# A change to a kernel

A Trainium2 kernel in raw Bass. Each change is traced through the code before it is run; then its result is given, and at the end why.

## The inputs

From the reference program:

~~~python
D_MODEL = 2048
BATCH = 1
SEQ = 256
DEPTH = 2
N_MIXERS = 2
N_POOL_LAYERS = (DEPTH + 1) // 2
N_ATTN_LAYERS = DEPTH // 2
EPS = 1e-6
POOL_WINDOWS = (2, 4, 8, 16)
N_POOL_GROUPS = 4
POOL_GROUP_DIM = D_MODEL // N_POOL_GROUPS
POOL_IN = 2 * D_MODEL
N_HEADS = 16
HEAD_DIM = D_MODEL // N_HEADS
ATTN_WIDTH = N_HEADS * HEAD_DIM
ROT_DIM = HEAD_DIM // 4
IDX_HEADS = 16
IDX_DIM = 64
IDX_ROT = IDX_DIM // 4
ROPE_THETA = 500000.0
TOP_K_MAX = 256
Q_BLOCK = 128
ATTN_SPLITS = (ATTN_WIDTH, 2 * ATTN_WIDTH, 3 * ATTN_WIDTH, 4 * ATTN_WIDTH,
               4 * ATTN_WIDTH + IDX_HEADS * IDX_DIM,
               4 * ATTN_WIDTH + IDX_HEADS * IDX_DIM + IDX_DIM)
ATTN_IN = 4 * ATTN_WIDTH + IDX_HEADS * IDX_DIM + IDX_DIM + IDX_HEADS
DEPTH_2 = 1
M_HEADS = 4
M_HEAD_DIM = 256
M_WIDTH = M_HEADS * M_HEAD_DIM
M_CHUNK = 128
CONV_WIDTH = 4
A_HEADS = 8
A_HEAD_DIM = 128
A_WIDTH = A_HEADS * A_HEAD_DIM
MOBA_BLOCK = 256
MOBA_TOPK = 3
ROPE_THETA_2 = 10000.0
D_FF = 4 * D_MODEL
def setup_inputs(seed=0):
    out = dict(first_inputs(seed))
    for name, value in second_inputs(seed + 1).items():
        if name != "x":
            out[name + "_2"] = value
    return out
def setup_inputs(seed=0):
    import zlib
    import numpy as np
    out = dict(_drawn_inputs(seed))
    spreads = {}
    factors = {'norm_g': 4.995, 'conv_b_2': 8.0, 'i_bias_2': 64.0}
    for name, (base, spread) in spreads.items():
        noise = np.random.default_rng([zlib.crc32(name.encode()), seed]).standard_normal(out[name].shape)
        drawn = base * np.exp(spread * noise) if base else spread * noise
        out[name] = __import__('jax').numpy.asarray(drawn.astype(out[name].dtype))
    for name, factor in factors.items():
        out[name] = (out[name] * factor).astype(out[name].dtype)
    return out
~~~

## The kernel

This version passes the check below. Parts that the changes do not touch are left out, as marked.

~~~python
from contextlib import ExitStack, contextmanager
import concourse.bass as bass
import numpy as np
from concourse import mybir
F32 = mybir.dt.float32
F32R = mybir.dt.float32r
I32 = mybir.dt.int32
ALU = mybir.AluOpType
ACT = mybir.ActivationFunctionType
P = 128
S = 256
NT = S // P
D = 2048
KC = D // P
NBLK = 512
KPC = 2
CPB = KC // KPC
RAW = 8
SPL = 4
AHEAD = 3
EPS = 1e-6
HD = 128
# ... lines 23 to 34 left out
C_ID, C_TRI, C_CUM, C_ONE, C_FRQ = 0, 128, 512, 640, 768
FRQ1, FRQI, FRQ2 = 16, 8, 64
C_ALL = C_FRQ + FRQ1 + FRQI + FRQ2
# ... lines 38 to 51 left out
RIDE = {u: 2 * KC + 2 * KC * (u - 2) for u in RIDERS.values()}
JOBS, SPLITS = {}, {}
def _jobs():
    n = s = 0
    for name, jobs, split in (
        ("norm0", 4, True), ("pool_v", 4, True), ("group", 4, True), ("norm1", 4, True), ("idx_q", 2, False),
# ... lines 58 to 74 left out
class Chain:
    def __init__(self, eng, sem):
        self.eng, self.sem, self.n, self.off = eng, sem, 0, 0
    def __call__(self, ins):
        ins.then_inc(self.sem, 1)
# ... lines 80 to 89 left out
def build(nc, x, c, positions, norm_g, mod_w, mod_b, pool_w_in, pool_w_grp, pool_scale, pool_w_out, attn_w_in,
# ... lines 91 to 93 left out
    with ExitStack() as ctx:
# ... lines 95 to 101 left out
        xa_hi, xa_lo = sb("xa_hi", [P, KC, S], F32R), sb("xa_lo", [P, KC, S], F32R)
        xb_hi, xb_lo = sb("xb_hi", [P, KC, S], F32R), sb("xb_lo", [P, KC, S], F32R)
        XA, XB = (xa_hi, xa_lo), (xb_hi, xb_lo)
        T = sb("T", [P, 4, 2 * D])
# ... lines 106 to 112 left out
        vec3 = sb("vec3", [P, 2 * KC])
# ... lines 114 to 116 left out
        csil = sb("csil", [P, KC])
        scl = sb("scl", [P, 2, KC])
        idx_w = sb("idx_w", [P, NT, IDX_HEADS])
        ifb = sb("ifb", [P, 8])
        small = sb("small", [P, 12, 8])
# ... lines 122 to 130 left out
        ps = ctx.enter_context(nc.psum_tensor("ps", [P, 8, 512], F32))
        ident, tri, cum = con[:, C_ID:C_ID + P], con[:, C_TRI:C_TRI + CAUS], con[:, C_CUM:C_CUM + P]
        ones, freqs = con[:, C_ONE:C_ONE + P], con[:, C_FRQ:C_ALL]
        def tok(i, cols=D, at=0):
            return T[:, i, at:at + NT * cols].rearrange("p (t n) -> p t n", t=NT)
        def feat(i, n=KC):
# ... lines 137 to 142 left out
        mod_acc = [sum_first[:, 0], sum_first[:, 1], wide[:], T[:, 0, 0:D], T[:, 0, D:2 * D], wide[:]]
# ... lines 144 to 158 left out
        gate_i, gate_u, gate_f, gate_w, cum_f, m_max, m_nmax, m_floor, m_e = (
            small[:, i, :].rearrange("p (t h) -> p t h", t=NT) for i in range(9))
        r_mix, r_ffn, r_out = (small[:, 11, 2 * i:2 * i + 2] for i in range(3))
        C_, G0, G1, PSC, MIXP, FFNP, CVB, MLN = (vec1[:, 16 * i:16 * i + 16] for i in range(8))
# ... lines 163 to 169 left out
        dve_step, act_step = sem("dve_step"), sem("act_step")
# ... lines 171 to 176 left out
        mod_sum, sum_taken, row_ready, row_stored = sem("mod_sum"), sem("sum_taken"), sem("row_ready"), sem("row_stored")
# ... lines 178 to 182 left out
        scl_ready, picked, qi_ready = sem("scl_ready"), sem("picked"), sem("qi_ready")
# ... lines 184 to 215 left out
        block = ctx.enter_context(nc.Block())
        @block.sync
        def _(sp):
            def load(src, b, j, B, first=False, cols=NBLK):
                if not first:
                    sp.wait_ge(lo_ready, B * CPB + (j + 1 - RAW))
                sp.dma_start(raw[:, j, :, 0:cols], src(b, j)).then_inc(landed[j], 16)
            def load_phase(name, cols=NBLK):
                B0, _, n = PHASES[name]
                src, u = SOURCES[name], RIDERS.get(name)
                for j in range(CPB):
# ... lines 227 to 236 stand in the diff
                            load(src, b, j, b + B0, cols=cols)
                            if u:
                                ride(u, b, j)
            sp.dma_start(con[:], consts).then_inc(in_landed, 16)
            for v, row, n, src in (
                (0, 0, 16, c[0]), (0, 16, 16, norm_g[0]), (0, 32, 16, norm_g[1]), (0, 48, 16, pool_scale[0]),
                (0, 64, 16, norm_mix_pre_2[0]), (0, 80, 16, norm_ffn_pre_2[0]), (0, 96, 16, conv_b_2[0]),
                (0, 112, 8, mlstm_norm_2[0]), (1, 0, 16, conv_w_2[0, 0]), (1, 16, 16, conv_w_2[0, 1]),
                (1, 32, 16, conv_w_2[0, 2]), (1, 48, 16, conv_w_2[0, 3]),
            ):
                sp.dma_start(stage[row:row + n, v, 0:P], src.rearrange("(r n) -> r n", n=P)).then_inc(vec_landed, 16)
            with nc.allow_non_contiguous_dma(reason="a position to a partition"):
                for i, pos in enumerate((positions, positions_2)):
                    sp.dma_start(posi[:, i, :], pos[0].rearrange("(t p) -> p t", p=P)).then_inc(in_landed, 16)
            for i, bias in enumerate((i_bias_2, f_bias_2)):
                sp.dma_start(ifb[:, 4 * i:4 * i + 4], bias[0:1, :].to_broadcast([P, 4])).then_inc(in_landed, 16)
            sp.dma_start(T0[:], x[0].rearrange("(t p) n -> p t n", p=P)).then_inc(x_landed, 16)
            mws = [mod_w[i].rearrange("(k p) (u n) -> p u k n", p=P, n=D) for i in range(2)]
            for u in range(2):
                for k in range(KC):
                    if u or k >= 4:
                        sp.wait_ge(mod_used, u * KC + k - 3)
                    sp.dma_start(mod_raw[:, k % 4, :], mws[0][:, u, k, :]).then_inc(mod_landed[k % 4], 16)
            def ride(u, b, j, first=False):
                if not first:
                    sp.wait_ge(mod_used, b * CPB + (RIDE[u] + j - 3))
                sp.dma_start(ride_raw[:, j % 4:j % 4 + 1, :],
                             mws[u // 3][:, u % 3, bass.ds(b * 4 + j // 2, 1), j % 2 * 1024:j % 2 * 1024 + 1024]
                             ).then_inc(ride_landed[j % 4], 16)
# ... lines 266 to 288 left out
            with sp.Fori(0, 3) as i:
# ... lines 290 to 294 left out
            for i in range(2 * NT):
                t, c0 = i % 2, i // 2 * (D // 2)
                sp.wait_ge(out_done, i + 1)
                sp.dma_start(out[0, t * P:(t + 1) * P, c0:c0 + D // 2], T3[:, t, c0:c0 + D // 2]
                             ).then_inc(out_stored, 16)
            sp.wait_ge(out_stored, 16 * 2 * NT)
        @block.gpsimd
        def _(pool):
# ... lines 303 to 306 left out
            def clear(u):
                nc.gpsimd.memset(mod_acc[u], 0.0).then_inc(acc_zero, 1)
# ... lines 309 to 311 left out
                pool.dma_start(mod_acc[u][0:1, :], mod_b[u // 3:u // 3 + 1, u % 3 * D:u % 3 * D + D]
# ... lines 313 to 315 left out
            pool.wait_ge(mod_used, 2 * KC)
            pool.dma_start(amat[:], windows).then_inc(amat_landed, 16)
            pool.wait_ge(tp_ready, JOBS["norm0"] + 4)
# ... lines 319 to 345 left out
        def _(act):
            step = Chain(act, act_step)
            def hi(B, o, cols=NBLK):
                lap = B + o // CPB
                act.wait_ge(landed[o % RAW], lap * 16 + 16)
                if not (isinstance(B, int) and B == 0 and o < SPL):
                    act.wait_ge(w_used, lap * CPB + (o % CPB + 1 - SPL))
                nc.scalar.copy(w_hi[:, o % SPL, :, 0:cols], raw[:, o % RAW, :, 0:cols]).then_inc(hi_ready, 1)
            def evac(dst, A, done, func=ACT.Copy, scale=None):
                act.wait_ge(w_used, done)
                if scale is not None:
                    for t in range(NT):
                        ins = nc.scalar.activation(dst[:, t, :], ps[:, bass.ds((A % 2) * 2 + t, 1), :]
                                                   .rearrange("p a n -> p (a n)"), func, scale=scale[:, t:t + 1])
                    ins.then_inc(acc_free, 1)
# ... lines 361 to 371 left out
            def blk(B, hooks=None, last=False, cols=NBLK):
                if hooks and AHEAD - 1 in hooks:
                    hooks[AHEAD - 1]()
                for o in range(AHEAD, CPB if last else CPB + AHEAD):
                    hi(B, o, cols if o < CPB else NBLK)
# ... lines 377 to 388 left out
            def root(i, n):
                act.wait_ge(ms_ready, i + 1)
                nc.scalar.activation(rs[:, 0:n], t8[:, 0:n], ACT.Sqrt).then_inc(root_ready, 1)
            def square(k, src, dst, junk):
                nc.scalar.activation(junk, src, ACT.Square, accum_out=dst).then_inc(sq_part, 1)
                act.wait_ge(sq_part, k + 1)
            def squares(k, b, junk, *srcs):
                for i, src in enumerate(srcs):
                    for t in range(NT):
                        square(k + (i * NT + t), src[:, t, :], ms_part[:, i, t, bass.ds(b, 1)], junk)
            def quarter(src, b):
                return src[:, :, bass.ds(b * NBLK, NBLK)]
            junk_a, junk_b = (X[1][:, 0:2, :].rearrange("p f t -> p (f t)") for X in (XA, XB))
            def feed(name, X, scale=None, shift=None):
                def group(g):
                    buf = (tmp[:], stage_f)[g % 2]
# ... lines 405 to 412 stand in the diff
                        for f in range(4):
                            ins = nc.scalar.activation(
                                buf[:, f, :], ps[:, p0 + f // 2, f % 2 * S:f % 2 * S + S], ACT.Identity,
                                bias=shift[:, 4 * g + f:4 * g + f + 1], scale=scale[:, 4 * g + f:4 * g + f + 1])
                        ins.then_inc(tp_evac, 1)
# ... lines 418 to 425 stand in the diff
            nc.scalar.activation(rot[:], rot[:], ACT.Sin).then_inc(rot_ready, 1)
            act.wait_ge(x_landed, 16)
# ... lines 428 to 435 stand in the diff
                evac(stage[:], A, B * CPB + CPB)
            pool_job = splits("pool_v", XB)
# ... lines 438 to 444 stand in the diff
            for o in range(AHEAD, CPB + AHEAD):
                hi(B0, o)
                if o in (4, 6, 8, 10):
                    g = (o - 4) // 2
                    act.wait_ge(tp_ready, jg + g)
                    evac(stage[:], A0 + g, B0 * CPB + 2 * g + 2)
                if o in (7, 9):
                    split(jg + (o - 7) // 2, sg + (o - 7) // 2, XA, (o - 7) // 2, tmp[:])
            def to_residual(name, job):
                def each(b, B, A):
                    act.wait_ge(tp_ready, job)
                    if COMBINED[name] or not isinstance(b, int):
# ... lines 457 to 462 stand in the diff
            phase("pool_out", to_residual("pool_out", JOBS["group"] + 4), pool_squares, at=4,
                  first={2: lambda: split(jg + 2, sg + 2, XA, 2, tmp[:]), 6: lambda: split(jg + 3, sg + 3, XA, 3, tmp[:])})
            pool_squares(3)
            root(1, NT)
            def to_stage(name, norm=None, scale=None):
                def each(b, B, A):
                    act.wait_ge(tp_ready, b + JOBS[name])
                    if norm:
                        act.wait_ge(x_ready, SPLITS[norm] + 4)
                    evac(stage[:], A, B * CPB + CPB, scale=scale)
                return each
            phase("idx_q", to_stage("idx_q", "norm1"), first=feed("norm1", XB, scl[:, 1, :], vec3[:, 16:32]))
            narrow("idx_kw", 80, JOBS["idx_kw"])
            def index_relu(b):
                act.wait_ge(staged, b + STAGED["qk"])
                for i in range(2):
                    act.wait_ge(sc_ready, b * 2 + (i + 1))
                    nc.scalar.activation(probs[:, i, :], ps[:, 6 + i, 0:CAUS], ACT.Relu).then_inc(relu_ready, 1)
            to_qk = to_stage("qk")
            B0, A0, n = PHASES["qk"]
            with act.Fori(0, n) as b:
                blk(b + B0, {8: lambda: index_relu(b)})
# ... lines 485 to 491 stand in the diff
            phase("gate", lambda b, B, A: evac(T3[:, :, bass.ds(b * NBLK, NBLK)], A, B * CPB + CPB, ACT.Silu))
            act.wait_ge(picked, 1)
            def copy_probs(h, i):
                act.wait_ge(pt_ready, h + 1)
                if i >= 2 or h >= DSA_HEADS:
                    act.wait_ge(pv_ready, h - 1)
                nc.scalar.copy(probs_t[:, i % 2, :], ps[:, 6 + i % 2, 0:CAUS]).then_inc(pt_copied, 1)
            def attention(h0, e0, heads, name, g0):
                for i in range(heads + 3):
                    if i < heads:
                        act.wait_ge(masked, h0 + i + 1)
                        for t, (a, z) in enumerate(((0, P), (P, CAUS))):
                            last = nc.scalar.activation(
                                probs[:, i % 2, a:z], probs[:, i % 2, a:z], ACT.Exp, bias=nmx[:, i % 2, t:t + 1],
                                scale=HD ** -0.5, accum_out=den[:, i % 4, t:t + 1])
# ... lines 507 to 530 left out
            phase("m_qk", to_stage("m_qk", scale=r_mix), conv_silu, at=9,
# ... lines 532 to 540 left out
            def decays():
# ... lines 542 to 545 left out
                nc.scalar.activation(m_floor, m_floor, ACT.Exp, scale=-1.0).then_inc(g_act, 1)
            B0, A0, n = PHASES["m_v"]
            act.wait_ge(res_done, 1)
            for b, hooks in enumerate(({3: forget_exp, 4: forget_log}, {9: decays})):
                blk(B0 + b, hooks)
                evac(m_v[:, :, b * NBLK:(b + 1) * NBLK], A0 + b, (B0 + b) * CPB + CPB, scale=r_mix)
# ... lines 552 to 563 left out
            phase("a_qk", to_stage("a_qk", scale=r_mix), first={4: mlstm_split(0), 6: mlstm_split(1)})
            phase("a_v", lambda b, B, A: evac(a_v[:, :, bass.ds(b * NBLK, NBLK)], A, B * CPB + CPB, scale=r_mix))
# ... lines 566 to 570 left out
            B0, A0, n = PHASES["branch"]
            def branch(b, first=False):
                B, A = b + B0, b * 2 + A0
                for o in range(AHEAD, CPB + AHEAD):
                    hi(B, o)
                    if o == 6:
                        if not first:
                            split(b + (JOBS["branch"] - 1), b + (SPLITS["branch"] - 1), XB, b - 1, tmp[:])
                        act.wait_ge(tp_ready, b + JOBS["branch"])
                        evac(stage[:], A, B * CPB + 4)
                act.wait_ge(x_ready, b + SPLITS["branch"])
                evac(tmp_t, A + 1, B * CPB + 8)
# ... lines 583 to 588 stand in the diff
                squares(b * NT + SQ["mix_out"], b, junk_a, quarter(T2, b))
            phase("mix_out", mix_out,
                  first={6: lambda: split(JOBS["branch"] + 3, SPLITS["branch"] + 3, XB, 3, tmp[:])})
            root(5, NT)
            for i in range(2 * NT):
                act.wait_ge(sum_ready, i + 1)
                t, c0 = i % 2, i // 2 * (D // 2)
                square(SQ["norm3"] + i, T3[:, t, c0:c0 + D // 2], ms_part[:, 1, t, i // 2:i // 2 + 1],
                       xa_lo[:, 0:4, :].rearrange("p f t -> p (f t)"))
            J, X0, C0 = JOBS["ffn"], SPLITS["ffn"], COMBINED["ffn"]
            def up(e, half, B, A, after=None):
                for h in range(2):
# ... lines 601 to 623 left out
                        split(e * 2 + (J + 3), e * 2 + (X0 + 3), XB, 2 * (1 - half) + 1, tmp[:])
                    take(0)
                blk(B, {6: mid, 10: lambda: take(1)})
                blk(B + 1, {6: lambda: take(2), 10: lambda: take(3)}, last=last)
                if last:
                    take(3)
            up(0, 0, FB, FA, after="norm")
            up(1, 1, FB + 2, FA + 2, after="up")
            dn(0, 0, FB + 4, FA + 4)
            with act.Fori(0, 3) as i:
                up(i * 2 + 2, 0, i * 8 + (FB + 6), i * 12 + (FA + 8))
# ... lines 635 to 640 stand in the diff
        @block.vector
        def _(dve):
            step = Chain(dve, dve_step)
            tt, ts, stt = nc.vector.tensor_tensor, nc.vector.tensor_scalar, nc.vector.scalar_tensor_tensor
            def lo(B, o, cols=NBLK):
                dve.wait_ge(hi_ready, (B + o // CPB) * CPB + (o % CPB + 1))
                part = slice(0, cols)
                tt(w_lo[:, o % SPL, :, part], raw[:, o % RAW, :, part], w_hi[:, o % SPL, :, part].bitcast(F32),
                   ALU.subtract).then_inc(lo_ready, 1)
            def blk(B, hooks=None, last=False, cols=NBLK, ride=None, b=None, ride_to=CPB + AHEAD):
                if hooks and AHEAD - 1 in hooks:
                    hooks[AHEAD - 1]()
                for o in range(AHEAD, CPB if last else CPB + AHEAD):
                    lo(B, o, cols if o < CPB else NBLK)
                    if ride and o < ride_to:
                        rider(ride, b, o)
                    if hooks and o in hooks:
                        hooks[o]()
            def phase(name, each=None, out=None, low=None, per=0, first=None):
                B0, A0, n = PHASES[name]
                u = RIDERS.get(name)
                if u and name != "pool_v":
                    for o in range(AHEAD):
                        rider(u, 0, o)
                blk(B0, first, ride=u, b=0)
                if each:
                    each(0, A0)
                if n > 1:
                    def hooks(b):
                        return {5: lambda: out(b - 1), 6: lambda: low(b - 1)} if out else None
                    with step.loop(1, n - 1 if u else n, per) as b:
                        blk(b + B0, hooks(b), ride=u, b=b)
                        if each:
                            each(b, b + A0)
                    if u:
                        blk(n - 1 + B0, hooks(n - 1), ride=u, b=n - 1, ride_to=CPB)
                        if each:
                            each(n - 1, n - 1 + A0)
            def leave(n, dst, scale=None, shift=None, bank=None):
                dve.wait_ge(tp_ready, n + 1)
                p0 = job_bank(n) if bank is None else bank
                src = ps[:, p0:p0 + 2, :].rearrange("p b (f t) -> p (b f) t", t=S)
                if scale is None:
                    nc.vector.tensor_copy(dst, src).then_inc(tp_evac, 1)
                elif shift is None:
                    tt(dst, src, scale.unsqueeze(2).to_broadcast([P, 4, S]), ALU.mult).then_inc(tp_evac, 1)
                else:
                    step(tt(dst, src, scale.unsqueeze(2).to_broadcast([P, 4, S]), ALU.mult))
                    tt(dst, dst, shift.unsqueeze(2).to_broadcast([P, 4, S]), ALU.add).then_inc(tp_evac, 1)
# ... lines 690 to 694 left out
            def outs(name, X, scale=None):
                def out(b):
                    leave(b + JOBS[name], tmp[:], None if scale is None else scale[:, bass.ds(b * 4, 4)])
                return out, lambda b: low_part(b + SPLITS[name], X, b, tmp[:])
            def newton(i, y, m, n):
                q = small[:, 9, 0:n]
# ... lines 701 to 704 left out
                step(ts(q, q, -0.5, 1.5, ALU.mult, ALU.add))
                step(tt(y, y, q, ALU.mult))
            def rstd(i, n, width, squares):
                dve.wait_ge(sq_part, squares)
                ts(t8[:, 0:n], ms[:, 0:n], 1.0 / width, EPS, ALU.mult, ALU.add).then_inc(ms_ready, 1)
                newton(i, rs[:, 0:n], t8[:, 0:n], n)
            def sum_parts(dst, k, n=4):
                part = ms_part[:, k]
                if n == 4:
                    step(tt(part[:, :, 0:2], part[:, :, 0:2], part[:, :, 2:4], ALU.add))
                step(tt(dst, part[:, :, 0], part[:, :, 1], ALU.add))
# ... lines 716 to 719 left out
            def feed(name, X, scale=None):
                bufs = (tmp[:], stage_f)
                def out(g):
                    if scale is not None:
                        leave(JOBS[name] + g, bufs[g % 2], scale[:, 4 * g:4 * g + 4])
# ... lines 725 to 735 left out
            def rotate(src, heads, half, at):
# ... lines 737 to 748 left out
                step(tt(x2, x2, tb, ALU.add))
# ... lines 750 to 758 left out
            for dst, turn in ((cos, 0.25), (sin, 0.0)):
                step(ts(turns, ang, 1.0 / (2 * np.pi), turn, ALU.mult, ALU.add))
                step(ts(turns, turns, MAGIC, None, ALU.add))
                step(ts(turns, turns, MAGIC, None, ALU.subtract))
                step(stt(dst, turns, -TWO_PI[0], ang, ALU.mult, ALU.add))
                for part in TWO_PI[1:]:
                    step(stt(dst, turns, -part, dst, ALU.mult, ALU.add))
                step(ts(dst, dst, 2 * np.pi * turn, PI_CLAMP, ALU.add, ALU.min))
# ... lines 767 to 773 left out
            for u in range(2):
                dve.wait_ge(bias_landed, 16 * u + 16)
                for k in range(KC):
                    dve.wait_ge(mod_landed[k % 4], 16 * (4 * u + k // 4 + 1))
                    stt(mod_acc[u], mod_raw[:, k % 4, :], csil[:, k:k + 1], mod_acc[u], ALU.mult, ALU.add
                        ).then_inc(mod_used, 1)
                    dve.wait_ge(mod_used, u * KC + k + 1)
                if u == 0:
                    rstd(0, NT, D, NT)
                    to_diag(rs)
            def rider(u, b, o):
                if o == 0 and isinstance(b, int):
                    dve.wait_ge(bias_landed, 16 * u + 16)
                c0 = b * CPB + (o % CPB + o // CPB * CPB)
                at = o % 2 * 1024
                lap = b * 2 + (2 * KC // 16 * 4 * (u - 2) + o // 4 + 1)
                dve.wait_ge(ride_landed[o % 4], lap * 16)
                acc = mod_acc[u][:, at:at + 1024]
# ... lines 792 to 810 stand in the diff
            phase("pool_v", None, out, low, first={**hooks, 2: first_riders})
            phase("pool_gate", first={5: lambda: out(3), 6: lambda: low(3)})
            B0, A0, _ = PHASES["group"]
            gout, glow = outs("group", XA, PSC)
            for o in range(AHEAD, CPB + AHEAD):
                lo(B0, o)
                if o in (4, 6, 8, 10):
                    g = (o - 4) // 2
                    dve.wait_ge(acc_free, A0 + g + 1)
                    tt(stage[:], stage[:], T1[:, :, NBLK * g:NBLK * g + NBLK], ALU.mult).then_inc(staged, 1)
                if o in (7, 9):
                    gout((o - 7) // 2)
# ... lines 823 to 827 left out
            def add_residual(name, k, dst):
                def each(b, A):
# ... lines 830 to 837 left out
                    ins = tt(dst[:, :, cols], dst[:, :, cols], stage[:], ALU.add)
                    if k == 1:
                        ins.then_inc(combined, 1)
                    else:
                        step(ins)
                        tt(stage[:], T0[:, :, cols], final_w[:, cols].unsqueeze(1).to_broadcast([P, NT, NBLK]),
                           ALU.mult).then_inc(staged, 1)
                return each
            phase("pool_out", add_residual("pool_out", 1, T2), per=1,
                  first={2: group_rest, 5: lambda: gout(3), 6: lambda: glow(3)})
            dve.wait_ge(sq_part, SQ["norm1"] + 8)
# ... lines 849 to 855 stand in the diff
                dve.sem_inc(staged, 1)
            def qi_out(b):
                leave(b + JOBS["idx_q"], qi_t[:, bass.ds(b * 4, 4), :])
            phase("idx_q", index_q, qi_out, lambda b: None, per=7, first=feed("norm1", XB))
            blk(PHASES["idx_kw"][0], {5: lambda: qi_out(1)}, cols=80)
            def kw_out():
                n = JOBS["idx_kw"]
                dve.wait_ge(tp_ready, n + 1)
                src = ps[:, 4, 0:2 * P].rearrange("p (t n) -> p t n", t=NT)
                step(nc.vector.tensor_copy(stage[:, :, 0:80], src[:, :, 0:80]))
                dve.sem_inc(tp_evac, 1)
# ... lines 867 to 882 left out
            def index_scores(b):
                for i in range(2):
                    dve.wait_ge(relu_ready, b * 2 + (i + 1))
                    for t, (a, z) in enumerate(((0, P), (P, CAUS))):
                        step(stt(score[:, a:z], probs[:, i, a:z], idx_w[:, t, bass.ds(b * 2 + i, 1)], score[:, a:z],
                                 ALU.mult, ALU.add))
            def carry():
                nc.vector.tensor_copy(small[:, 10, 0:1], posf[:, 0, 0:1])
# ... lines 891 to 911 left out
            step(tt(pick[:], score, tri, ALU.add))
            dve.sem_inc(picked, 1)
            def attention(h0, e0, heads, name, g0, mask, gate):
                for i in range(heads + 2):
                    if i < heads:
# ... lines 917 to 920 left out
                        for t, (a, z) in enumerate(((0, P), (P, CAUS))):
                            step(nc.vector.tensor_tensor_reduce(
                                out=probs[:, b, a:z], in0=ps[:, 4 + b, a:z], in1=mask[:, a:z], scale=1.0,
                                scalar=FAR, op0=ALU.add, op1=ALU.max, accum_out=mx[:, b, t:t + 1]))
                        ts(nmx[:, b, :], mx[:, b, :], -(HD ** -0.5), None, ALU.mult).then_inc(masked, 1)
                    if i >= 6 and i % 4 == 2 and i < heads:
                        n = (i - 6) // 4
                        leave(JOBS[name] + n, x_tmp, bank=2)
                    if i >= 6 and i % 4 == 3 and i < heads:
                        low_part(SPLITS[name] + (i - 7) // 4, XA, g0 + (i - 7) // 4, x_tmp)
                    if 2 <= i < heads + 2:
# ... lines 932 to 938 left out
                        for t in range(NT):
# ... lines 940 to 942 left out
                            else:
                                step(stt(dst, src, rden[:, b, t:t + 1], gate[:, t, j * HD:j * HD + HD],
# ... lines 945 to 948 left out
            def rest(name, n, g, bank):
                return {5: lambda: leave(JOBS[name] + n, x_tmp, bank=bank),
# ... lines 951 to 955 left out
            def output_rstd():
# ... lines 957 to 964 left out
                ts(m2, m2, 1.0 / D, EPS, ALU.mult, ALU.add).then_inc(ms_ready, 1)
# ... lines 966 to 970 left out
            def first_output(t):
                step(stt(T2[:, t, :], T0[:, t, :], r_out[:, t:t + 1], final_w, ALU.mult, ALU.mult))
                if t:
                    dve.sem_inc(res_done, 1)
            def conv(b, f):
# ... lines 976 to 979 left out
                col = b * 4 + f
                w = [vec2[:, bass.ds(col + 16 * k, 1)] for k in range(4)]
                step(ts(tmp[:, f, :], u, w[3], CVB[:, bass.ds(col, 1)], ALU.mult, ALU.add))
                for k in range(3):
                    lag = 3 - k
                    step(stt(tmp[:, f, lag:S], u[:, 0:S - lag], w[k], tmp[:, f, lag:S], ALU.mult, ALU.add))
# ... lines 986 to 994 left out
            def log_gates():
                dve.wait_ge(tp_ready, JOBS["m_if"] + 1)
                src = ps[:, 6, 0:16].rearrange("p (t n) -> p t n", t=NT)
                for k, dst in ((0, gate_i), (1, gate_f)):
                    step(tt(dst, src[:, :, 4 * k:4 * k + 4], r_mix.unsqueeze(2).to_broadcast([P, NT, 4]), ALU.mult))
                    step(tt(dst, dst, ifb[:, 4 * k:4 * k + 4].unsqueeze(1)
                            .to_broadcast([P, NT, 4]), ALU.add))
# ... lines 1002 to 1006 left out
            def forget_one():
                dve.wait_ge(g_act, 1)
                step(ts(gate_w, gate_u, 1.0, None, ALU.add))
                dve.sem_inc(g_in, 1)
                step(ts(cum_f, gate_w, -1.0, 1e-30, ALU.add, ALU.max))
# ... lines 1012 to 1027 left out
            def exponents():
                dve.wait_ge(g_mm, 2)
                dve.wait_ge(res_stored, 32)
                for h in range(M_HEADS):
                    for t, (a, z) in enumerate(((0, P), (P, CAUS))):
                        at = h % 2 * S
                        step(nc.vector.tensor_tensor_reduce(
                            out=m_dec[:, h, a:z], in0=ps[:, 4 + h // 2, at:at + z - a], in1=tri[:, a:z], scale=1.0,
                            scalar=0.0, op0=ALU.add, op1=ALU.max, accum_out=m_max[:, t, h:h + 1]))
                step(ts(m_nmax, m_max, -1.0, None, ALU.mult))
                step(tt(m_floor, m_max, cum_f, ALU.add))
# ... lines 1039 to 1044 left out
            for i in range(M_HEADS + 2):
                if i < M_HEADS:
# ... lines 1047 to 1049 left out
                    for t, (a, z) in enumerate(((0, P), (P, CAUS))):
                        step(nc.vector.tensor_tensor_reduce(
                            out=probs[:, i % 2, a:z], in0=ps[:, 4 + i % 2, a:z], in1=m_dec[:, i, a:z], scale=S ** -0.5,
                            scalar=0.0, op0=ALU.mult, op1=ALU.add, accum_out=den[:, i % 2, t:t + 1]))
# ... lines 1054 to 1067 left out
            def mlstm_stage(n):
                if n:
                    dve.wait_ge(tp_ready, JOBS["mlstm"] + n)
                for t in range(NT):
                    for h in range(2):
                        j = 2 * n + h
                        step(stt(stage[:, t, h * S:h * S + S], m_num[:, j, t, :],
# ... lines 1075 to 1077 left out
            def mlstm_out(n):
                leave(JOBS["mlstm"] + n, x_tmp, MLN[:, 4 * n:4 * n + 4], bank=6)
# ... lines 1080 to 1102 left out
            def branch(b, first=False):
                B, A = b + B0, b * 2 + A0
                cols = bass.ds(b * NBLK, NBLK)
                for o in range(AHEAD, CPB + AHEAD):
                    lo(B, o)
# ... lines 1108 to 1116 left out
                tt(stage[:], stage[:], tmp_t, ALU.add).then_inc(staged, 1)
# ... lines 1118 to 1132 left out
            def add_scaled(src, done):
                for i in range(2 * NT):
                    t, c0 = i % 2, i // 2 * (D // 2)
                    dst = T3[:, t, c0:c0 + D // 2]
                    stt(dst, src[:, t, c0:c0 + D // 2], rs[:, t:t + 1], dst, ALU.mult, ALU.add).then_inc(done, 1)
# ... lines 1138 to 1156 left out
            def dn(e, half, B, A, last=False):
                def add(q):
                    dve.wait_ge(acc_free, A + (q + 1))
                    cols = slice(q * NBLK, q * NBLK + NBLK)
                    y = T1[:, :, cols]
                    tt(y, y, stage[:], ALU.add).then_inc(combined, 1)
# ... lines 1163 to 1166 left out
                def mid():
                    if not last:
                        low_part(e * 2 + (X0 + 3), XB, 2 * (1 - half) + 1, tmp[:])
                    add(0)
                blk(B, {5: (lambda: None) if last else (lambda: leave(e * 2 + (J + 3), tmp[:])),
                        6: mid, 10: lambda: add(1)})
                blk(B + 1, {6: lambda: add(2), 10: lambda: add(3)}, last=last)
                if last:
                    add(3)
# ... lines 1176 to 1189 left out
        def _(pe):
            mm = nc.tensor.matmul
            def chunk(B, j, X, k0, A, first, last):
                pe.wait_ge(lo_ready, B * CPB + (j + 1))
                bank = (A % 2) * 2
                for k in range(KPC):
                    for t in range(NT):
                        x_hi, x_lo = (v[:, k0 + k, t * P:(t + 1) * P] for v in X)
                        h, l = (w[:, j % SPL, k, :] for w in (w_hi, w_lo))
                        dst = ps[:, bank + t, :]
                        mm(dst, x_hi, h, start=first and k == 0, stop=False)
                        mm(dst, x_hi, l, start=False, stop=False)
                        ins = mm(dst, x_lo, h, start=False, stop=last and k == KPC - 1)
                ins.then_inc(w_used, 1)
            def narrow(name, X, cols, hooks):
# ... lines 1205 to 1207 left out
                for j in range(CPB):
                    pe.wait_ge(lo_ready, B * CPB + (j + 1))
                    for k in range(KPC):
                        x_hi, x_lo = (v[:, KPC * j + k, :] for v in X)
                        h, l = (w[:, j % SPL, k, 0:cols] for w in (w_hi, w_lo))
                        mm(dst, h, x_hi, start=j == 0 and k == 0, stop=False)
                        mm(dst, l, x_hi, start=False, stop=False)
                        ins = mm(dst, h, x_lo, start=False, stop=j == CPB - 1 and k == KPC - 1)
                    ins.then_inc(w_used, 1)
                    if j in hooks:
                        hooks[j]()
            def turn_back(name, cols, dst, width):
                pe.wait_ge(acc_free, PHASES[name][1] + 1)
                pe.wait_ge(tp_evac, JOBS[name])
                for t in range(NT):
                    ins = nc.tensor.transpose(dst[:, t * width:t * width + cols], stage[0:cols, 0, t * P:(t + 1) * P],
                                              ident[0:cols, 0:cols])
                ins.then_inc(tp_ready, 1)
# ... lines 1226 to 1244 left out
            def job(n, src, ready, value, bank=None):
                pe.wait_ge(ready, value)
                if bank is not None or not isinstance(n, int):
# ... lines 1248 to 1250 left out
                p0 = job_bank(n) if bank is None else bank
                for f in range(4):
                    for t in range(NT):
                        at = f % 2 * S + t * P
                        dst, part = ps[:, p0 + f // 2, at:at + P], src[:, t, f * P:(f + 1) * P]
                        if ready is xn_ready:
                            ins = mm(dst, part, rs_diag[:, t, :], start=True, stop=True)
                        else:
                            ins = nc.tensor.transpose(dst, part, ident)
                ins.then_inc(tp_ready, 1)
# ... lines 1261 to 1263 left out
                src = src[:, :, g * NBLK:(g + 1) * NBLK]
                if name == "norm3":
                    job(JOBS[name] + g, src, sum_ready, g // 2 * 2 + 2)
                else:
                    job(JOBS[name] + g, src, xn_ready, i + 1)
            def feed(name, i, src):
                def start():
                    norm_job(name, i, src, 0)
                    norm_job(name, i, src, 1)
                return {-1: start, 1: lambda: norm_job(name, i, src, 2), 3: lambda: norm_job(name, i, src, 3)}
            pe.wait_ge(vec_landed, 16 * 12)
# ... lines 1275 to 1285 stand in the diff
                for q in range(4):
# ... lines 1287 to 1297 stand in the diff
                pe.wait_ge(tp_evac, n)
                p0 = job_bank(n)
                for f in range(4):
                    for u in range(NT):
                        ins = mm(ps[:, p0 + f // 2, f % 2 * S:f % 2 * S + S],
                                 stage[:, u, f * P:(f + 1) * P], amat[:, bass.ds(b, 1), u, :].rearrange("p a t -> p (a t)"),
                                 start=u == 0, stop=u == NT - 1)
                ins.then_inc(tp_ready, 1)
            pe.wait_ge(amat_landed, 16)
            phase("pool_v", XA, pool, first=hooks, ready=SPLITS["norm0"])
            phase("pool_gate", XA, first={3: lambda: pool(3)})
            pe.wait_ge(tp_evac, JOBS["pool_v"] + 4)
            total_gate(2, P)
            B0, A0, _ = PHASES["group"]
            pe.wait_ge(x_ready, SPLITS["pool_v"] + 4)
            group_job = stage_job("group")
            for j in range(CPB):
                if j % 2 == 0:
                    pe.wait_ge(acc_free, A0 + j // 2 - 1)
                chunk(B0, j, XB, KPC * j, A0 + j // 2, j % 2 == 0, j % 2 == 1)
                if j == 5:
                    pe.wait_ge(sum_taken, 1)
                if j in (5, 7):
# ... lines 1321 to 1330 stand in the diff
            idx_q_job, qk_job = stage_job("idx_q"), stage_job("qk")
            phase("idx_q", XB, idx_q_job, first=hooks, ready=SPLITS["norm1"])
            narrow("idx_kw", XB, 80, {3: lambda: idx_q_job(1)})
            def ki_job():
                pe.wait_ge(staged, STAGED["idx_kw"] + 1)
                pe.wait_ge(tp_evac, JOBS["idx_kw"])
                for t in range(NT):
                    ins = nc.tensor.transpose(ps[:, 6, t * P:(t + 1) * P], stage[:, t, 0:P], ident)
                ins.then_inc(tp_ready, 1)
            def index_scores(b):
                pe.wait_ge(qi_ready, b + 1)
                if not isinstance(b, int):
                    pe.wait_ge(relu_ready, b * 2)
                for i in range(2):
                    rows = slice(i * 64, i * 64 + 64)
                    for t, (a, z) in enumerate(((0, P), (P, CAUS))):
                        ins = mm(ps[:, 6 + i, a:z], qi_now[rows, t * P:(t + 1) * P], ki_t[rows, 0:z - a],
                                 start=True, stop=True)
                    ins.then_inc(sc_ready, 1)
# ... lines 1350 to 1361 left out
            def attention(h0, e0, heads, name, q, k, v, ready, value, free, rows_of=1, width=HD):
                for i in range(heads + 3):
                    if i < heads:
# ... lines 1365 to 1367 left out
                        for t, (a, z) in enumerate(((0, P), (P, CAUS))):
                            for r in range(rows_of):
                                ins = mm(ps[:, 4 + i % 2, a:z], q(i, r)[:, t * P:(t + 1) * P], k(i, r)[:, 0:z - a],
                                         start=r == 0, stop=r == rows_of - 1)
                        ins.then_inc(lg_ready, 1)
                    if 1 <= i <= heads:
# ... lines 1374 to 1377 left out
                        for dst, src in ((0, 0), (P, P), (2 * P, 2 * P)):
                            ins = nc.tensor.transpose(ps[:, 6 + b, dst:dst + P], probs[:, b, src:src + P], ident)
                        ins.then_inc(pt_ready, 1)
                    if name and i >= 6 and i % 4 == 2 and i < heads:
                        n = (i - 6) // 4
                        job(JOBS[name] + n, stage, staged, STAGED[name] + n + 1, bank=2)
                    if 2 <= i < heads + 2:
# ... lines 1385 to 1390 left out
                        mm(ps[:, b, 0:width], probs_t[:, b, 0:P], v(i - 2, 0), start=True, stop=True)
                        mm(ps[:, b, width:2 * width], probs_t[:, b, P:2 * P], v(i - 2, 0), start=True, stop=False)
                        mm(ps[:, b, width:2 * width], probs_t[:, b, 2 * P:CAUS], v(i - 2, 1), start=False, stop=True
# ... lines 1394 to 1397 left out
            def rest(name, n):
                return {3: lambda: job(JOBS[name] + n, stage, staged, STAGED[name] + n + 1, bank=4)}
# ... lines 1400 to 1407 left out
            def cumulate():
                pe.wait_ge(g_in, 3)
                mm(ps[:, 6, 0:4], cum, gate_f[:, 0, :], start=True, stop=True)
                mm(ps[:, 6, 4:8], cum, gate_f[:, 1, :], start=True, stop=False)
                mm(ps[:, 6, 4:8], ones, gate_f[:, 0, :], start=False, stop=True).then_inc(g_mm, 1)
            def spread():
                pe.wait_ge(g_in, 4)
                for h in range(M_HEADS):
                    for t in range(NT):
                        at = h % 2 * S + t * P
                        ins = mm(ps[:, 4 + h // 2, at:at + P], ones, m_diag[:, t, h, :], start=True, stop=True)
                ins.then_inc(g_mm, 1)
# ... lines 1420 to 1428 left out
            def mlstm_job(n):
                return lambda: job(JOBS["mlstm"] + n, stage, staged, STAGED["mlstm"] + n + 1, bank=6)
# ... lines 1431 to 1489 left out
def shape_constants():
# ... lines 1491 to 1499 left out
    col = C_FRQ
    for theta, width, half in ((500000.0, 32, FRQ1), (500000.0, 16, FRQI), (10000.0, 128, FRQ2)):
        con[:, col:col + half] = theta ** (-np.arange(half) * 2.0 / width)
        col += half
    win = np.zeros((len(WINDOWS), S, S), np.float64)
    for g, w in enumerate(WINDOWS):
        for t in range(S):
            lo = max(t + 1 - w, 0)
            win[g, lo:t + 1, t] = 1.0 / (t + 1 - lo)
# ... lines 1509 to 1529 left out
~~~

## The check

Each version is built for the chip and then run in the instruction-level simulator with its race detector on. The run must end, and the outputs must be finite and agree with the reference within bounds. A version can fail by a data race, a semaphore race, a deadlock, NaN or inf, wrong values, a read of memory that it has not written, or a refusal by the build. The simulator fills memory that was never written with NaN and refuses most reads of bytes that still belong to an earlier tile. The race detector takes semaphore waits and drains, with what follows from them, as order. Queue order serves between TensorE's matmuls and transposes, except in the row-tile case below; on another engine it does not order a compute instruction's write after an earlier compute instruction's read, whatever the distance. It also counts as data races, when nothing orders them, two engines on one PSUM bank and 32-partition quadrant, reads included; two matmuls from different row tiles of one tiling mode into one bank and quadrant; and two Pool instructions in which different Q7 cores both read or both write the same 16 partitions, the cores being counted from each operand's start partition. A wait on an engine's compute instruction covers its earlier compute instructions. Most reads of SBUF or PSUM bytes last written under another tensor's name are refused, padding included.

## Change 1, to the kernel above

~~~diff
--- before.py
+++ after.py
@@ -227,10 +227,12 @@
                     load(src, 0, j, B0, first=B0 == 0, cols=cols)
                     if name == "v" and j == 0:
                         sp.wait_ge(qi_ready, 8)
-                    if u == 2 and j == 0:
-                        sp.wait_ge(scl_ready, 1)
-                    if u:
-                        ride(u, 0, j, first=u == 2 and j < 4)
+                    if u and B0:
+                        ride(u, 0, j)
+                if B0 == 0:
+                    sp.wait_ge(scl_ready, 2)
+                    for j in range(CPB):
+                        ride(u, 0, j, first=j < 4)
                 if n > 1:
                     with sp.Fori(1, n) as b:
                         for j in range(CPB):
@@ -405,8 +407,8 @@
                     if shift is not None:
                         n = JOBS[name] + g
                         act.wait_ge(tp_ready, n + 1)
-                        if g == 0:
-                            act.wait_ge(scl_ready, 1 if name == "norm0" else 2)
+                        if name == "norm0" or g == 0:
+                            act.wait_ge(scl_ready, min(g + 1, 2) if name == "norm0" else 3)
                         if g >= 2:
                             act.wait_ge(x_ready, SPLITS[name] + g - 1)
                         p0 = job_bank(n)
@@ -418,8 +420,14 @@
                     split(JOBS[name] + g, SPLITS[name] + g, X, g, buf)
                 def start():
                     group(0)
+                    if name == "norm0":
+                        hi(0, 1)
                     group(1)
+                    if name == "norm0":
+                        hi(0, 2)
                 return {2: start, 3: lambda: group(2), 5: lambda: group(3)}
+            def load_sqrt(i):
+                nc.scalar.activation(small[:, 10, i:i + 1], ones[:, 0:1], ACT.Sqrt)
             act.wait_ge(vec_done, 1)
             nc.scalar.activation(csil[:], C_, ACT.Silu).then_inc(csil_ready, 1)
             act.wait_ge(sin_in, 1)
@@ -428,8 +436,7 @@
             for t in range(NT):
                 square(t, T0[:, t, :], ms[:, t:t + 1], xb_lo[:, 0:8, :].rearrange("p f t -> p (f t)"))
             root(0, NT)
-            for o in range(AHEAD):
-                hi(0, o)
+            hi(0, 0)
             def pool_v(b, B, A):
                 act.wait_ge(tp_ready, b + JOBS["pool_v"])
                 act.wait_ge(x_ready, SPLITS["norm0"] + 4)
@@ -438,7 +445,7 @@
             phase("pool_v", pool_v, pool_job, first=feed("norm0", XA, scl[:, 0, :], vec3[:, 0:16]))
             phase("pool_gate", lambda b, B, A: evac(T1[:, :, bass.ds(b * NBLK, NBLK)], A, B * CPB + CPB, ACT.Silu),
                   first={6: lambda: pool_job(3)})
-            act.wait_ge(mod_sum, 3)
+            act.wait_ge(mod_sum, 4)
             nc.scalar.copy(wide[:].rearrange("p (b n) -> p b n", b=4), ps[:, 4:8, :]).then_inc(sum_taken, 1)
             B0, A0, _ = PHASES["group"]
             jg, sg = JOBS["group"], SPLITS["group"]
@@ -457,6 +464,7 @@
                         act.wait_ge(combined, b + COMBINED[name])
                     evac(stage[:], A, B * CPB + CPB)
                 return each
+            load_sqrt(1)
             def pool_squares(b):
                 act.wait_ge(combined, b + 1)
                 squares(b * NT + SQ["norm1"], b, junk_b, quarter(T2, b))
@@ -485,7 +493,7 @@
                 to_qk(b, b + B0, b + A0)
             act.wait_ge(res_stored, 16)
             phase("v", lambda b, B, A: evac(T2[:, :, bass.ds(b * NBLK, NBLK)], A, B * CPB + CPB))
-            act.wait_ge(mod_sum, 6)
+            act.wait_ge(mod_sum, 7)
             nc.scalar.copy(wide[0:1, :].rearrange("p (b n) -> p b n", b=4), ps[0:1, 4:8, :]).then_inc(row_ready, 1)
             act.wait_ge(row_ready, 1)
             act.dma_start(gate_row, wide[0:1, :]).then_inc(row_stored, 16)
@@ -583,6 +591,7 @@
             branch(0, first=True)
             with act.Fori(1, n) as b:
                 branch(b)
+            load_sqrt(2)
             def mix_out(b, B, A):
                 evac(T2[:, :, bass.ds(b * NBLK, NBLK)], A, B * CPB + CPB)
                 act.wait_ge(acc_free, A + 1)
@@ -635,6 +644,7 @@
                 dn(i * 2 + 1, 1, i * 8 + (FB + 8), i * 12 + (FA + 10))
                 up(i * 2 + 3, 1, i * 8 + (FB + 10), i * 12 + (FA + 14))
                 dn(i * 2 + 2, 0, i * 8 + (FB + 12), i * 12 + (FA + 16))
+            load_sqrt(3)
             dn(7, 1, FB + 30, FA + 44, last=True)
             last_squares(3)
             root(7, NT)
@@ -792,19 +802,21 @@
                 stt(acc, ride_raw[:, o % 4, :], csil[:, bass.ds(b * 4 + o // 2, 1)], acc, ALU.mult, ALU.add
                     ).then_inc(mod_used, 1)
                 dve.wait_ge(mod_used, c0 + (RIDE[u] + 1))
-            def shift_scale(i, u):
-                dve.wait_ge(mod_sum, u + 2)
-                bank = 2 if i == 0 else 6
-                step(nc.vector.tensor_copy(vec3[:, 16 * i:16 * i + 16], ps[:, bank, 0:KC]))
-                step(stt(scl[:, i, :], ps[:, bank, KC:2 * KC], 1.0, (G0, G1)[i], ALU.add, ALU.mult))
+            def shift_scale(i, sums, shift_bank, scale_bank, part=slice(0, KC)):
+                dve.wait_ge(mod_sum, sums)
+                shift, scale = ps[:, shift_bank, 0:KC], ps[:, scale_bank, KC:2 * KC]
+                step(nc.vector.tensor_copy(vec3[:, 16 * i:16 * i + 16][:, part], shift[:, part]))
+                step(stt(scl[:, i, part], scale[:, part], 1.0, (G0, G1)[i][:, part], ALU.add, ALU.mult))
                 dve.sem_inc(scl_ready, 1)
-            shift_scale(0, 0)
-            for o in range(AHEAD):
-                lo(0, o)
+            shift_scale(0, 2, 0, 1, slice(0, 4))
+            shift_scale(0, 3, 0, 2, slice(4, KC))
+            lo(0, 0)
             hooks = feed("norm0", XA)
             first_low = hooks[2]
             def first_riders():
                 first_low()
+                lo(0, 1)
+                lo(0, 2)
                 for o in range(AHEAD):
                     rider(2, 0, o)
             out, low = outs("pool_v", XB)
@@ -849,7 +861,7 @@
             sum_parts(ms[:, 0:NT], 0)
             rstd(1, NT, D, SQ["norm1"] + 8)
             to_diag(rs)
-            shift_scale(1, 3)
+            shift_scale(1, 6, 6, 6)
             def index_q(b, A):
                 dve.wait_ge(acc_free, A + 1)
                 rotate(stage[:], 8, FRQI, FRQ1)
@@ -1275,11 +1287,13 @@
             pe.wait_ge(in_landed, 16 * 5)
             nc.tensor.transpose(ps[:, 4, 0:120], stage[0:120, 0, 0:P], ident[0:120, 0:120])
             nc.tensor.transpose(ps[:, 5, 0:64], stage[0:64, 1, 0:P], ident[0:64, 0:64]).then_inc(vec_tp, 1)
-            def total(u, bank, col):
+            def total(u, banks, col):
                 pe.wait_ge(mod_used, RIDE[u] + 2 * KC if u >= 2 else KC * (u + 1))
                 for f in range(KC):
-                    ins = mm(ps[:, bank, col + f:col + f + 1], mod_acc[u][:, f * P:(f + 1) * P], ones[:, 0:1],
+                    ins = mm(ps[:, banks[f >= 4], col + f:col + f + 1], mod_acc[u][:, f * P:(f + 1) * P], ones[:, 0:1],
                              start=True, stop=True)
+                    if u == 1 and f == 3:
+                        ins.then_inc(mod_sum, 1)
                 ins.then_inc(mod_sum, 1)
             def total_gate(u, rows):
                 pe.wait_ge(mod_used, RIDE[u] + 2 * KC)
@@ -1287,11 +1301,11 @@
                     ins = mm(ps[0:rows, 4 + q, :], ones[:, 0:rows], mod_acc[u][:, q * NBLK:(q + 1) * NBLK],
                              start=True, stop=True)
                 ins.then_inc(mod_sum, 1)
-            total(0, 2, 0)
+            total(0, (0, 0), 0)
             hooks = feed("norm0", 0, T0)
             pe.wait_ge(vec_done, 1)
             hooks.pop(-1)()
-            total(1, 2, KC)
+            total(1, (1, 2), KC)
             def pool(b):
                 n = b + JOBS["pool_v"]
                 pe.wait_ge(acc_free, b + (PHASES["pool_v"][1] + 1))
@@ -1321,10 +1335,10 @@
                     group_job((j - 5) // 2)
             phase("pool_out", XA, first={-1: lambda: group_job(2), 3: lambda: group_job(3)}, ready=SPLITS["group"])
             pe.wait_ge(tp_evac, JOBS["group"] + 4)
-            total(3, 6, 0)
-            total(4, 6, KC)
+            total(3, (6, 6), 0)
+            total(4, (6, 6), KC)
             norm_job("norm1", 1, T2, 0)
-            pe.wait_ge(scl_ready, 2)
+            pe.wait_ge(scl_ready, 3)
             norm_job("norm1", 1, T2, 1)
             hooks = feed("norm1", 1, T2)
             hooks.pop(-1)
~~~

### Trace

**Step 1. Hunks in order.**
- SP `load_phase`: for `B0 == 0`, the eight loads come first, then `scl_ready` 2, then eight rides.
- ACT `feed`: norm0 group g waits `scl_ready` min(g+1, 2); norm1 waits 3.
- ACT `start`: `hi(0,1)` after group 0 and `hi(0,2)` after group 1. `load_sqrt(i)` writes `small[:, 10, i]` from `ones`. Only `hi(0,0)` remains ahead of the phase.
- ACT `mod_sum` waits: 3 to 4 and 6 to 7. `load_sqrt(1..3)` is placed before pool_out, mix_out and the last dn.
- DVE `shift_scale`: takes sums, two banks and a part, and is called twice for norm0. `lo(0,1)` and `lo(0,2)` move behind `first_low`. The norm1 call waits `mod_sum` 6 on bank 6.
- PE `total`: two banks, with an extra `mod_sum` increment at u=1, f=3. The norm1 wait becomes `scl_ready` 3.

**Step 2. mod_sum count.** `total(0)` gives 1. `total(1)` gives 2 at f=3 and 3 at f=15. `total_gate(2, P)` gives 4, `total(3)` 5, `total(4)` 6 and the gate for u=5 gives 7. The waits are 2 and 3 (DVE, norm0), 4 (ACT copy of banks 4-7), 6 (DVE, norm1) and 7 (ACT row). Each matches its producer. At f=3 the matmul carries one increment, and the final one lands on f=15, a different instruction. All printed waits are renumbered.

**Step 3. scl_ready count.** The two norm0 calls give 1 and 2, and norm1 gives 3. SP waits 2, ACT waits 1, 2, 2, 2 and then 3, and PE waits 3. All increments come from DVE after `step`, in order. No wait reaches a value early.

**Step 4. Are the columns the right ones?** `total(0, (0, 0), 0)` writes bank 0, columns 0-15. `total(1, (1, 2), KC)` writes f=0..3 to bank 1, columns 16-19, and f=4..15 to bank 2, columns 20-31. The first call reads bank 0 columns 0:4 and bank 1 columns 16:20. The second reads bank 0 columns 4:16 and bank 2 columns 20:32. `vec3` and `scl` receive 0:4 and then 4:16. ACT group 0 uses 0:4 only, and group 1 uses 4:8 after value 2. Every column is written before its read. Each DVE instruction has one PSUM tensor input, which the Trainium skill's PSUM page requires.

**Step 5. Bank conflict?** While DVE reads banks 0 and 1 at `mod_sum` 2, PE may still run f=4..15. Those write bank 2. The skill's PSUM page counts a conflict per bank and quadrant, so bank 2 against 0/1 is clean. Had the split kept bank 2 for f=0..3, it would have collided. After `mod_sum` 3, PE can reach `chunk(0, 0, ...)`, whose bank is `(0 % 2) * 2`, so it writes banks 0 and 1. Can that meet DVE's reads of bank 0? The chunk waits `lo_ready` 1, and `lo(0,0)` is issued after both `shift_scale` calls, whose reads are each closed by `step`. Bank 2 is next written in block 1, later still. The vector transposes used banks 4 and 5. Norm jobs use `job_bank`, whose body is left out; the jobs themselves are unchanged, and the "group" path reads banks 4-7 only after `tp_evac`.

**Step 6. Deadlock at the start?** PE order: total 0, norm jobs 0 and 1, total 1, then chunk 0.
- ACT group 0 needs norm job 0 and `scl_ready` 1. Group 1 needs norm job 1 and `scl_ready` 2, which depends only on total 1. The modulation loads are issued before these.
- ACT `hi(0,1)` needs `landed[1]`; SP now issues that load with no wait. Since o < SPL, there is no `w_used` wait.
- DVE `lo(0,0)` needs `hi(0,0)`, placed before the phase. `first_low` needs ACT groups 0 and 1. `lo(0,1)` and `lo(0,2)` then meet `hi_ready` 2 and 3.
- PE chunk 1 needs `lo_ready` 2, then norm job 2 runs; ACT group 2 follows `hi(0,3)`.

Could `first_low` need group 2, which now lies behind `lo(0,1)`? DVE `feed`'s hook table is left out. ACT's `start` covers groups 0 and 1 only, and no printed line shows a third group in DVE hook 2. No cycle is visible.

**Step 7. Rides.** Rides 0-3 are free. Ride 4 waits `mod_used` 33, given by `rider(2, 0, 0)`. Ride 7 waits 36, from the rider at o=3, which follows `lo(0,3)`. None needs block 1's loads. The first block 1 load waits `lo_ready` 1, already met. The middle case `ride(2, b, j)` in the loop is unchanged. `if u and B0` keeps the other phases' rides interleaved as before. Ride slots and `landed` values keep their per-slot order.

**Step 8. Removed protection.** Formerly loads 1-7 sat behind `scl_ready` 1, and so did `hi(0,1)` through `landed[1]`. Do `raw[1..7]` share bytes with `mod_raw` or `sum_first`? The definitions are left out. Load 0 already ran without that wait, and no printed line ties these names together. `ride_raw` now waits for value 2, that is, all of total 1; that is the equivalent of the old guard. ACT group 0 may now overlap the rest of total 1: it writes `tmp` and the first four chunks of `xa_hi`, while PE reads `mod_acc[1]` from column 512 up. A printed alias between them is absent as well. DVE writes nothing to XA or `w_lo` before the second `shift_scale`, which waits for total 1 to finish.

**Step 9. hi/lo ordering.** `hi_ready` still rises in the order of o = 0, 1, 2, 3, and so does `lo_ready`. The loop in `blk` starts at 3 after hook 2. No chunk is converted twice or skipped.

**Step 10. load_sqrt.** The output is SBUF [P,1] F32 at `small[:, 10, 1..3]`. `carry` writes column 0 only, and the gates use rows 0-8, `newton` row 9, `r_*` row 11. The three columns are distinct, so there is no write after write. `ones` comes from `con`; PE waits `in_landed` before `vec_tp`, and ACT follows through `vec_done`. Input 1.0 gives a finite root. Nobody reads the result.

**Step 11. norm1.** `shift_scale(1, 6, 6, 6)` reads bank 6, columns 0:16 and 16:32, as `total(3)` and `total(4)` wrote them. PE holds norm job 1 until `scl_ready` 3, and ACT's first group waits 3. This is consistent.

**Step 12. Weighing.** No fault follows from the printed lines. The riskiest new access is PE writing bank 2 while DVE reads banks 0/1, followed by chunk 0 into banks 0/1. `banks[f >= 4]` closes the first, and `lo(0, 0)` after both `shift_scale` calls closes the second. The residual risk lies in unseen aliases of `raw` and `sum_first`. The forecast is a pass.

Verdict before the run: it passes the check (chance of passing: 82 in 100).

### Result

The version passed the check.

## Why change 1 passed

A near version failed with a data race:

~~~text
PsumBankConflict: PSUM bank conflict (core 0): DVE READ(ps) and the earlier PE WRITE(ps) both use PSUM bank 2, partitions 0-31, and nothing orders them: the earlier instruction is PE instruction #47 and engine DVE is only synchronized with PE instructions through #38.
Prior Instruction I-9816 :  PE Matmult out=[dt.float32@ps_set+1052:[[4096, 128], [1, 1]]] in=[dt.float32@con_set+640:[[856, 128], [1, 1]], dt.float32@T_set+15872:[[16384, 128], [1, 128]]] start_tensor_calc=True stop_tensor_calc=True tile_size=(128, 128) tile_position=(0, 0) 
[cut]
~~~

From that version to this one (the hunks that bear on the fault; 2 others are left out):

~~~diff
--- before.py
+++ after.py
@@ -803,13 +803,12 @@
                     ).then_inc(mod_used, 1)
                 dve.wait_ge(mod_used, c0 + (RIDE[u] + 1))
-            def shift_scale(i, sums, part=slice(0, KC)):
+            def shift_scale(i, sums, shift_bank, scale_bank, part=slice(0, KC)):
                 dve.wait_ge(mod_sum, sums)
-                bank = 2 if i == 0 else 6
-                shift, scale = ps[:, bank, 0:KC], ps[:, bank, KC:2 * KC]
+                shift, scale = ps[:, shift_bank, 0:KC], ps[:, scale_bank, KC:2 * KC]
                 step(nc.vector.tensor_copy(vec3[:, 16 * i:16 * i + 16][:, part], shift[:, part]))
                 step(stt(scl[:, i, part], scale[:, part], 1.0, (G0, G1)[i][:, part], ALU.add, ALU.mult))
                 dve.sem_inc(scl_ready, 1)
-            shift_scale(0, 2, slice(0, 4))
-            shift_scale(0, 3, slice(4, KC))
+            shift_scale(0, 2, 0, 1, slice(0, 4))
+            shift_scale(0, 3, 0, 2, slice(4, KC))
             lo(0, 0)
             hooks = feed("norm0", XA)
@@ -1289,8 +1288,8 @@
             nc.tensor.transpose(ps[:, 4, 0:120], stage[0:120, 0, 0:P], ident[0:120, 0:120])
             nc.tensor.transpose(ps[:, 5, 0:64], stage[0:64, 1, 0:P], ident[0:64, 0:64]).then_inc(vec_tp, 1)
-            def total(u, bank, col):
+            def total(u, banks, col):
                 pe.wait_ge(mod_used, RIDE[u] + 2 * KC if u >= 2 else KC * (u + 1))
                 for f in range(KC):
-                    ins = mm(ps[:, bank, col + f:col + f + 1], mod_acc[u][:, f * P:(f + 1) * P], ones[:, 0:1],
+                    ins = mm(ps[:, banks[f >= 4], col + f:col + f + 1], mod_acc[u][:, f * P:(f + 1) * P], ones[:, 0:1],
                              start=True, stop=True)
                     if u == 1 and f == 3:
@@ -1303,9 +1302,9 @@
                              start=True, stop=True)
                 ins.then_inc(mod_sum, 1)
-            total(0, 2, 0)
+            total(0, (0, 0), 0)
             hooks = feed("norm0", 0, T0)
             pe.wait_ge(vec_done, 1)
             hooks.pop(-1)()
-            total(1, 2, KC)
+            total(1, (1, 2), KC)
             def pool(b):
                 n = b + JOBS["pool_v"]
~~~

The place most likely to break is the first `shift_scale`, which now runs while `total(1, ...)` is still issuing. The extra increment at `f == 3` raises `mod_sum` to 2, and DVE reads PSUM while PE goes on with f=4..15.

The near version kept one bank, 2, for all these sums. Its message names a PE write at `ps_set+1052`. That is 2·512 + 28, or bank 2, column 16+12, so f=12. DVE was ordered only through #38 and the write is #47, nine matmuls later. Counting back from f=12 gives f=3, the matmul that carries the early increment. The DVE instruction is not printed; it is likely a read of the first `shift_scale`. The columns differed, but the deciding rule, in the check's text and on the skill's PSUM page, goes by bank and quadrant.

Here `banks[f >= 4]` with `total(1, (1, 2), KC)` sends f=4..15 to bank 2. The call `shift_scale(0, 2, 0, 1, slice(0, 4))` reads only banks 0 and 1. Bank 2 is read after `mod_sum` 3, when `total(1)` has ended. PE returns to banks 0 and 1 in chunk 0, which needs `lo_ready` 1, and `lo(0, 0)` stands after both calls, each read closed by `step`. The kernel before the change waited for the whole of `total(1)`.

On a chip. No chip run of this version is shown, and a pass in the simulator leaves that open.

The trace in hindsight. The forecast was right. Step 5 decided it: it saw that keeping bank 2 for f=0..3 would collide, which is what the near version's run reported, and closed chunk 0 with `lo(0, 0)`. Recounted: `mod_sum` reaches 7 and `scl_ready` 3; ride 4 waits 33 and ride 7 waits 36; the first load of block 1 waits `lo_ready` 1. Steps 5, 6 and 8 leaned on left-out lines: the body of `job_bank`, DVE's `feed` hooks, and the placement of `raw` and `sum_first`. The near message shows `mod_acc[1]` read inside `T_set`, which step 8 could not see. The pass settles these doubts for the simulator only.

To carry over. When a semaphore increment is moved into the middle of a run of matmuls so that a reader can start early, check that the matmuls still to come write a different PSUM bank or 32-partition quadrant from those read; disjoint columns of one bank and quadrant are not enough.
